# Hybrid SSM and attention layer, gated FFN, modulated attention and retention layer

A Trainium2 kernel in raw Bass, and a series of changes to it. Each change is traced through the code, then its result is given.

Weights arrive as 1024-column units: ScalarE copies each into `whi`, DVE subtracts to get `wlo`, and PE multiplies both parts with the split activations `gh` and `gl`. The rings `whi` and `wlo` hold `SPLIT = 4` units, and ScalarE and DVE work `LEAD = 4` units ahead of PE: the first split of `B_FF` that DVE issues after the 15 blocks of slots is unit `LEAD`. PE accumulates most weight products in PSUM banks 0 to 3 in two alternating groups, which DVE or ScalarE evacuates, while banks 4 to 7 mainly serve norms, state-space steps and attention. A `Fori` loop on each of ScalarE, DVE and PE runs most of the FFN groups, and the last group ends in the row norm for the second layer. Counting semaphores order everything between engines, among them `s_hi`, `s_lo`, `s_used` and `s_evac`.

## The inputs

The reference program's inputs, by name, type and shape:

~~~text
x: float32 [1, 256, 2048]
norm1_w: float32 [1, 2048]
w_in: float32 [1, 2048, 5648]
q_norm_w: float32 [1, 128]
k_norm_w: float32 [1, 128]
ssm_conv_w: float32 [1, 4, 1536]
ssm_conv_b: float32 [1, 1536]
dt_bias: float32 [1, 16]
a_log: float32 [1, 16]
d_skip: float32 [1, 16]
ssm_norm_w: float32 [1, 1024]
w_out: float32 [1, 2048, 2048]
norm2_w: float32 [1, 2048]
w_up: float32 [1, 2048, 11264]
ffn_conv_w: float32 [1, 3, 11264]
ffn_conv_b: float32 [1, 11264]
w_down: float32 [1, 5632, 2048]
c_2: float32 [1, 2048]
norm_gain_2: float32 [1, 2048]
w_ada_2: float32 [1, 2048, 6144]
b_ada_2: float32 [1, 6144]
w_in_2: float32 [1, 2048, 7168]
w_out_2: float32 [1, 2048, 2048]
ret_decay_logit_f_2: float32 [1, 4]
ret_decay_logit_b_2: float32 [1, 4]
final_gain_2: float32 [2048]
~~~

## The kernel

This version passes the check below. Parts that the changes do not touch are left out, as marked.

~~~python
from contextlib import ExitStack
import concourse.bass as bass
from concourse import mybir
F32 = mybir.dt.float32
F32R = mybir.dt.float32r
ALU = mybir.AluOpType
ACT = mybir.ActivationFunctionType
AX_X = mybir.AxisListType.X
P = 128
S = 256
D = 2048
DT = D // P
EPS = 1e-6
SCALE = float(P) ** -0.5
HEADS = 8
SSM_HEADS = 16
FF_TILES = 44
FF_GROUPS = FF_TILES // 4
RET_HEADS = 4
RAW = 8
SPLIT = 4
LEAD = 4
B_IN, B_OUT, B_FF = 0, 11, 15
B_IN2 = B_FF + 3 * FF_GROUPS
B_OUT2 = B_IN2 + 14
BLOCKS = B_OUT2 + 4
G_IN, G_OUT, G_FF = 0, 11, 15
# ... lines 28 to 34 left out
OUT_TILES = [8, 9, 10, 11, 12, 13, 14, 15, 0, 1, 2, 3, 4, 5, 6, 7]
OUT_UNITS = ([(0, k) for k in range(6)] + [(1, k) for k in range(6)] + [(0, 6), (0, 7), (1, 6), (1, 7)]
             + [(2, k) for k in range(8)] + [(3, k) for k in range(8)])
def head_tile(low, high, h):
    return low + h if h < 4 else high + h - 4
X_PARTS = ((0, 2), (2, 4), (4, 8), (8, 12), (12, 16))
COLS = dict(norm1=16, norm2=16, ssm_norm=8, q_norm=1, k_norm=1, gain2=16, final=16, b_ada=48,
# ... lines 42 to 46 left out
N_PARAMS = _n
ADA_TILES = 3 * D // P
ADA_STEP = 6
def build(nc, xT, weights, w_dt, w_ada, c_rows, params, const1, const2, outT):
    ctx = ExitStack()
    with ctx:
# ... lines 53 to 62 left out
        def sem(name):
            return ctx.enter_context(nc.semaphore(name))
        X, _ = place("X", [P, DT, S])
# ... lines 66 to 101 left out
        SQY = [buf[:, :, :, :].rearrange("p a b s -> p (a b) s") for buf in (PTS1, SB1)]
        YB = VS1[:, :, :, :].rearrange("p a b s -> p a (b s)")
# ... lines 104 to 112 left out
        TH, _ = place("TH", [P, 8, S], offset=area)
# ... lines 114 to 121 left out
        SQR = c2[:, 2:4, :, :]
        SQX4, _ = place("SQX4", [P, 2, 4, S], offset=ada_at)
        PS = ctx.enter_context(nc.psum_tensor("PS", [P, 8, 512], F32))
        def col(name, i=0, n=1):
            return prm[:, AT[name] + i:AT[name] + i + n]
        own = PS[:, 4:8, 0:S]
        rcol = small[:, 228:232].rearrange("p (k c) -> p k c", k=2)
        SQUARES, SUMS = (0, 4, 8, 15), (0, 3, 6, 7)
        late_par = ((G_IN2 - 1) % 2, (G_OUT2 + 3) % 2)
        def near_tile(k, t):
            return CG[:, t, :] if k == 2 else SQX4[:, 1, t, :]
        TURNS = (3, 5, 7, 9, 11, 13, 15)
        def spread(k):
            return PS[:, 2 * late_par[k - 2] + 1, 0:S]
        def acc_tiles(par):
            return PS[:, 2 * par:2 * par + 2, :].rearrange("p b (t s) -> p (b t) s", t=2)
# ... lines 138 to 146 left out
        s_ready = sem("s_ready")
        s_sq, s_sum, s_ss, s_root, s_rb = (sem("s_sq"), sem("s_sum"), sem("s_ss"), sem("s_root"), sem("s_rb"))
        s_dve, s_act = sem("s_dve"), sem("s_act")
        s_base, s_tap, s_silu = sem("s_base"), sem("s_tap"), sem("s_silu")
        s_fbase, s_ftap, s_fsilu, s_prod, s_ah, s_al = (sem("s_fbase"), sem("s_ftap"), sem("s_fsilu"),
                                                       sem("s_prod"), sem("s_ah"), sem("s_al"))
        s_wdth, s_wdtl, s_dtp = sem("s_wdth"), sem("s_wdtl"), sem("s_dtp")
        s_sp, s_spe, s_spl, s_la = sem("s_sp"), sem("s_spe"), sem("s_spl"), sem("s_la")
# ... lines 155 to 205 left out
            x = X[:, 0:4, :]
            pool.tensor_tensor(x, x, rb[:, :].unsqueeze(1).to_broadcast([P, 4, S]), ALU.mult).then_inc(s_pool, 1)
        @block.scalar
        def _(act):
            links = [0]
            def link(ins):
                links[0] += 1
                ins.then_inc(s_act, 1)
                act.wait_ge(s_act, links[0])
            def split(blk, j):
                blk, j = blk + j // RAW, j % RAW
                act.wait_ge(s_raw[j], blk * 16 + 16)
                act.wait_ge(s_used, blk * RAW + j + 1)
                act.activation(whi[:, j % SPLIT, :], raw[:, j, :], ACT.Copy).then_inc(s_hi, 1)
            def group(blk):
                for j in range(8):
                    split(blk, LEAD + j)
            def squares(k, c, buf):
                if k == 2 and c == 3:
                    act.wait_ge(s_al, FF_GROUPS)
                elif c >= 2:
                    act.wait_ge(s_sum, SUMS[k] + c - 1)
                if c < 3 or k < 2:
                    act.activation(buf[:, (c > 0) * 1, :, :], X[:, 4 * c:4 * c + 4, :], ACT.Square).then_inc(s_sq, 1)
                    return
                for t in range(4):
                    act.wait_ge(s_tile, 4 * (k - 2) + t + 1)
                    act.activation(near_tile(k, t), X[:, 12 + t, :], ACT.Square).then_inc(s_sq, 1)
                    if t == 0:
                        act.activation(small[:, 241:242], col("eps"), ACT.Sqrt).then_inc(s_warm, 1)
                    if k == 3 and t < 3:
                        gained(12 + t, SQUARES[k] + 4 + t)
            def gained(t, squared):
                act.wait_ge(s_sq, squared)
                act.activation(X[:, t, :], X[:, t, :], ACT.Copy, scale=col("final", t)).then_inc(s_gain, 1)
            def root(k, n):
                act.wait_ge(s_ss, k + 1)
                act.activation(rb[:, :], PS[:, 4, 0:S], ACT.Sqrt, bias=col("eps"), scale=1.0 / n).then_inc(s_root, 1)
            def column_root(k):
                act.wait_ge(s_ss, k + 1)
                act.activation(rcol[:, k - 2, :], PS[:, 2 * late_par[k - 2], 0:2], ACT.Sqrt, bias=col("eps"),
                               scale=1.0 / D).then_inc(s_rcol, 1)
            def scaled_hi(name, first, end):
                for t in range(first, end):
                    act.activation(gh[:, t, :], X[:, t, :], ACT.Copy, scale=col(name, t)).then_inc(s_gh, 1)
            act.dma_start(prm[:, :], params).then_inc(s_prm, 16)
# ... lines 252 to 274 left out
            def ssm_silu(g):
                act.wait_ge(s_tap, 12 * (g + 1))
                act.activation(U[:, 4 * g:4 * g + 4, 3:3 + S], conv_acc[:, :, :], ACT.Silu).then_inc(s_silu, 1)
            def gate_silu(buf, at, evac, signal):
                act.wait_ge(s_evac, evac)
                act.activation(buf[:, at:at + 4, :], buf[:, at:at + 4, :], ACT.Silu).then_inc(signal, 1)
            def head_squares(h):
                if h == 0:
# ... lines 283 to 286 left out
                q = head_tile(Q0, Q1, h)
                act.activation(PTS1[:, h % 2, :, :], QKVZ[:, q:q + 5:4, :], ACT.Square).then_inc(s_nsq, 1)
            def head_root(h):
                act.wait_ge(s_nr, h + 1)
                if h >= 2:
                    act.wait_ge(s_qk, 2 * h - 2)
                act.activation(SB1[:, h % 2, :, :], PS[:, 6 + h % 2, :].rearrange("p (c d) -> p c d", c=2), ACT.Sqrt,
                               bias=col("eps"), scale=1.0 / P).then_inc(s_nrt, 1)
            def attention(step, h, layer):
                H = layer * HEADS + h
                SB, PTS, VS = (SB2, PTS2, VS2) if layer else (SB1, PTS1, VS1)
# ... lines 298 to 309 left out
                if step == 3:
# ... lines 311 to 313 left out
                    act.activation(PTS[:, h % 2, :, :], PS[:, 5, :].rearrange("p (c d) -> p c d", c=2),
                                   ACT.Copy).then_inc(s_pts, 1)
                if step == 5 and layer == 0:
                    act.wait_ge(s_pv, H + 1)
                    if h < 4:
                        act.activation(QKVZ[:, Q0 + h, :], PS[:, 6, 0:S], ACT.Copy).then_inc(s_ahi, 1)
                    else:
                        act.activation(gh[:, 8 + h, :], PS[:, 6, 0:S], ACT.Copy).then_inc(s_ahi, 1)
                if step == 5 and layer == 1 and h >= 4:
                    act.wait_ge(s_gated, h + 1)
                    act.activation(gh[:, 8 + h, :], QB[:, ZA2 + h, :], ACT.Copy).then_inc(s_ahi, 1)
            def attention_slot(n, b, h0, layer):
                for h in range(h0, h0 + 4):
                    step = n - (b + 2 * (h - h0))
                    if 0 <= step < 6:
                        attention(step, h, layer)
            def converted(k, buf, a, b):
                src = a + 2 * k if k < 4 else b + 2 * (k - 4)
                act.activation(gh[:, 2 * k:2 * k + 2, :], buf[:, src:src + 2, :], ACT.Copy).then_inc(s_gh, 1)
            def slot1(n):
                if n < 4:
                    squares(0, n, SQX1)
                if n == 4:
                    act.wait_ge(s_wdt, 16)
                    act.activation(wdt_h[:, :], wdt_f[:, :], ACT.Copy).then_inc(s_wdth, 1)
                if n == 6:
                    root(0, D)
                g, j = n // 8 - 1, n % 8
                if 0 <= g < 3:
                    if j < 4:
                        ssm_base(g, j)
                    if j == 6:
                        ssm_silu(g)
                if n == 10:
                    act.wait_ge(s_sp, 1)
                    act.activation(DTW[:, 2, :], DTW[:, 1, :], ACT.Exp, scale=-1.0).then_inc(s_spe, 1)
                    act.activation(small[:, 168:169], col("a_log"), ACT.Exp).then_inc(s_spe, 1)
                if n == 11:
                    act.wait_ge(s_sp, 2)
                    act.activation(DTW[:, 4, :], DTW[:, 3, :], ACT.Ln).then_inc(s_spl, 1)
                if n == 20:
                    act.wait_ge(s_ac, 1)
                    act.activation(small[0:16, 256:512], PS[0:16, 7, S:2 * S], ACT.Copy).then_inc(s_at, 1)
                if n == 32:
                    act.wait_ge(s_crow, 16)
                    act.activation(c_act[:, :], c_act[:, :], ACT.Silu).then_inc(s_c, 1)
                if n == 33:
                    gate_silu(QKVZ, Z, G_IN + 4 + 2, s_z)
                if n == 41:
                    gate_silu(QKVZ, Z + 4, G_IN + 5 + 2, s_z)
                if 35 <= n < 35 + SSM_HEADS:
                    h = n - 35
                    act.wait_ge(s_e, 3 * h + 3)
                    act.activation(EM[:, h % 3, :, :], EM[:, h % 3, :, :], ACT.Exp).then_inc(s_ex, 1)
                for g in range(2):
                    if n == 53 + g:
                        act.wait_ge(s_yo, 16)
                        act.activation(SQY[g], QKVZ[:, Z + 4 * g:Z + 4 * g + 4, :], ACT.Square).then_inc(s_ysq, 1)
                    if n == 55 + g:
                        act.wait_ge(s_ysum, g + 1)
                        act.activation(YB[:, g, :], PS[:, 6 + g, 0:S], ACT.Sqrt, bias=col("eps"), scale=1.0 / 512
                                       ).then_inc(s_yrt, 1)
                for b, h0 in ((58, 0), (80, 4)):
                    h, odd = divmod(n - b, 2)
                    if not odd and 0 <= h < 4:
                        head_squares(h0 + h)
                    if not odd and 1 <= h < 5:
                        head_root(h0 + h - 1)
                if 0 <= n - (IN_SLOTS - 8) < 6:
# ... lines 383 to 399 left out
            def ffn_base(i, val):
                src, dst = (UV, CV) if val else (UG, CG)
                for t in range(4):
                    k = (i * 4 + t + (FF_TILES if val else 0)) * 4 + AT["ffn_conv"]
                    act.activation(dst[:, t, :], src[:, t, 2:2 + S], ACT.Identity, bias=prm[:, bass.ds(k, 1)],
                                   scale=prm[:, bass.ds(k + 3, 1)]).then_inc(s_fbase, 1)
            def ffn_silu(i):
                act.wait_ge(s_ftap, i * 16 + 8)
                act.activation(CG[:, :, :], CG[:, :, :], ACT.Silu).then_inc(s_fsilu, 1)
            def ffn_hi(i, hi=ah):
                act.wait_ge(s_prod, i + 1)
                act.activation(hi[:, :, :], CG[:, :, :], ACT.Copy).then_inc(s_ah, 1)
# ... lines 412 to 420 left out
            def ffn(i):
                blk = i * 3 + (B_FF - 1)
                grp = i * 6 + (G_FF - 4)
                split(blk, LEAD)
                ffn_silu(i - 1)
                for j in range(1, 4):
                    split(blk, LEAD + j)
                ffn_hi(i - 1)
                for j in range(4, 8):
                    split(blk, LEAD + j)
                split(blk + 1, LEAD)
                act.wait_ge(s_evac, grp + 3)
                ffn_base(i, False)
                for j in range(1, 8):
                    split(blk + 1, LEAD + j)
                split(blk + 2, LEAD)
                act.wait_ge(s_evac, grp + 4)
                ffn_base(i, True)
                for j in range(1, 8):
                    split(blk + 2, LEAD + j)
                    if i is last and j == 2:
                        ffn_silu(i)
                    if i is last and j == 5:
                        ffn_hi(i, ah2)
            last = FF_GROUPS - 1
            with act.Fori(1, last) as i:
                ffn(i)
            ffn(last)
            for d in range(4):
                if d < 3:
                    split(B_IN2 - 1, LEAD + 2 * d)
                    split(B_IN2 - 1, LEAD + 2 * d + 1)
                    act.wait_ge(s_evac, G_IN2 - 4 + d + 3)
                squares(2, d, SQX2)
            column_root(2)
            for t in range(DT):
                act.wait_ge(s_h, t + 1)
                act.activation(gh[:, t, :], TH[:, t % 8, :], ACT.Identity, bias=modT[:, t:t + 1]).then_inc(s_gh, 1)
                if t in TURNS:
                    split(B_IN2 - 1, LEAD + 6 + TURNS.index(t))
            act.dma_start(c2[:, :, :, :], const2).then_inc(s_c2, 16)
            def slot2(n):
# ... lines 463 to 475 left out
                for r in range(RET_HEADS):
# ... lines 477 to 483 left out
                    if step == 3:
                        act.wait_ge(s_or, r + 1)
                        if r >= 2:
                            act.wait_ge(s_rsum, r - 1)
                        act.activation(SQR[:, r % 2, :, :], QB[:, VR2 + 2 * r:VR2 + 2 * r + 2, :], ACT.Square
                                       ).then_inc(s_rsq, 1)
                    if step == 5:
# ... lines 491 to 523 left out
        def _(dve):
            links = [0]
            def link(ins):
                links[0] += 1
                ins.then_inc(s_dve, 1)
                dve.wait_ge(s_dve, links[0])
            def split(blk, j):
                blk, j = blk + j // RAW, j % RAW
                dve.wait_ge(s_hi, blk * RAW + j + 1)
                dve.tensor_tensor(wlo[:, j % SPLIT, :], raw[:, j, :], whi[:, j % SPLIT, :].bitcast(F32),
                                  ALU.subtract).then_inc(s_lo, 1)
            def group(blk):
                for j in range(8):
                    split(blk, LEAD + j)
            def finished(last, grp):
                dve.wait_ge(s_used, last + 1 + SPLIT)
                dve.wait_ge(s_evac, grp + 2)
            def add_to_x(last, grp, par, first):
                finished(last, grp)
                x = X[:, first:first + 4, :]
                dve.tensor_tensor(x, acc_tiles(par), x, ALU.add).then_inc(s_evac, 1)
            def scaled_lo(base, name, first, end):
                for t in range(first, end):
                    dve.wait_ge(s_gh, base + t + 1)
                    dve.scalar_tensor_tensor(gl[:, t, :], X[:, t, :], col(name, t), gh[:, t, :].bitcast(F32),
                                             ALU.mult, ALU.subtract).then_inc(s_gl, 1)
            def sum_chunk(k, c, buf):
                dve.wait_ge(s_sq, SQUARES[k] + c + 1)
                if c > 1:
                    dve.wait_ge(s_sum, SUMS[k] + c - 1)
                dve.tensor_tensor(buf[:, 0, :, :], buf[:, 0, :, :], buf[:, 1, :, :], ALU.add).then_inc(s_sum, 1)
            def fold(k, c, buf):
                dve.wait_ge(s_sum, SUMS[k] + c)
                link(dve.tensor_tensor(buf[:, 0, 0:2, :], buf[:, 0, 0:2, :], buf[:, 0, 2:4, :], ALU.add))
                dve.tensor_tensor(buf[:, 0, 0, :], buf[:, 0, 0, :], buf[:, 0, 1, :], ALU.add).then_inc(s_fold, 1)
            def near(k, t, buf, count):
                dve.wait_ge(s_sq, SQUARES[k] + 4 + t)
                dve.wait_ge(s_near, count)
                dve.wait_ge(s_fold, k + 1)
                dve.tensor_tensor(buf[:, 0, 0, :], buf[:, 0, 0, :], near_tile(k, t), ALU.add).then_inc(s_near, 1)
            def column_inverse(k):
                dve.wait_ge(s_rcol, k - 1)
                dve.reciprocal(rcol[:, k - 2, :], rcol[:, k - 2, :]).then_inc(s_icol, 1)
                dve.wait_ge(s_spread, k - 1)
            def inverse_root(k):
                dve.wait_ge(s_root, k + 1)
                dve.reciprocal(rb[:, :], rb[:, :]).then_inc(s_rb, 1)
# ... lines 571 to 580 left out
            def ssm_evac(g):
                finished(8 * (B_IN + g) + 7, G_IN + g)
                dve.wait_ge(s_rb, 1)
                dve.tensor_tensor(U[:, 4 * g:4 * g + 4, 3:3 + S], acc_tiles((G_IN + g) % 2),
                                  rb[:, :].unsqueeze(1).to_broadcast([P, 4, S]), ALU.mult).then_inc(s_evac, 1)
            def ssm_taps(g, t):
                w = 5 * (4 * g + t)
                dve.wait_ge(s_base, 4 * g + t + 1)
                for k in range(3):
                    if k:
                        dve.wait_ge(s_tap, 12 * g + 3 * t + k)
                    dve.scalar_tensor_tensor(conv_acc[:, t, :], U[:, 4 * g + t, 2 - k:2 - k + S],
                                             col("ssm_conv", w + 3 - k), conv_acc[:, t, :], ALU.mult, ALU.add
                                             ).then_inc(s_tap, 1)
            def land(g):
                finished(8 * (B_IN + g) + 7, G_IN + g)
                dve.tensor_tensor(QKVZ[:, 4 * (g - 3):4 * (g - 3) + 4, :], acc_tiles((G_IN + g) % 2),
                                  rb[:, :].unsqueeze(1).to_broadcast([P, 4, S]), ALU.mult).then_inc(s_evac, 1)
            W = [DTW[:, k, :] for k in range(6)]
            def dt_steps(n):
                if n == 10:
                    dve.wait_ge(s_dtp, 1)
                    link(dve.tensor_tensor(W[0][:, 0:S], PS[:, 5, 0:S], rb[:, :], ALU.mult))
                    dve.tensor_scalar(W[0][:, 0:S], W[0][:, 0:S], col("dt_bias"), None, ALU.add)
                    link(dve.tensor_copy(W[0][:, S:], col("decay", 0, 8)))
                    dve.scalar_tensor_tensor(W[1], W[0], -1.0, W[0], ALU.mult, ALU.max).then_inc(s_sp, 1)
                if n == 11:
                    dve.wait_ge(s_spe, 1)
                    dve.tensor_scalar(W[3], W[2], 1.0, None, ALU.add).then_inc(s_sp, 1)
                    dve.wait_ge(s_sp, 2)
                    link(dve.tensor_scalar(W[1], W[3], 1.0, None, ALU.is_equal))
                if n == 12:
                    link(dve.scalar_tensor_tensor(W[5], W[3], -1.0, W[1], ALU.add, ALU.add))
                    link(dve.reciprocal(W[5], W[5]))
                if n == 13:
                    dve.wait_ge(s_spl, 1)
                    link(dve.tensor_tensor(W[4], W[4], W[1], ALU.add))
                    link(dve.tensor_tensor(W[4], W[4], W[5], ALU.mult))
                if n == 14:
                    link(dve.tensor_tensor(W[4], W[4], W[2], ALU.mult))
                    link(dve.scalar_tensor_tensor(small[:, 248:256], W[0][:, S:], 0.0, W[4][:, S:], ALU.min, ALU.subtract))
                    link(dve.scalar_tensor_tensor(W[1][:, 0:S], W[0][:, 0:S], 0.0, W[4][:, 0:S], ALU.max, ALU.add))
                if n == 15:
                    dve.wait_ge(s_spe, 2)
                    dve.tensor_scalar(W[3][:, 0:S], W[1][:, 0:S], small[:, 168:169], -1.0, ALU.mult, ALU.mult).then_inc(s_la, 1)
                if n == 18:
                    dve.wait_ge(s_dtr, 1)
                    dve.tensor_copy(small[:, 16:48], PS[:, 5, 0:32]).then_inc(s_dts, 1)
                    dve.tensor_copy(small[:, 88:120], PS[:, 5, 32:64]).then_inc(s_dts, 1)
            NB = small[:, 176:224].rearrange("p (k h) -> p k h", k=3)
            def bias_steps():
                dve.wait_ge(s_ac, 1)
                dve.wait_ge(s_at, 1)
                dve.tensor_scalar(NB[:, 0, :], PS[:, 7, 0:16], -1.0, None, ALU.mult)
                link(dve.tensor_scalar(NB[:, 2, :], PS[:, 7, 16:32], -1.0, None, ALU.mult))
                dve.tensor_tensor(NB[:, 1, :], PS[:, 7, 32:48], NB[:, 0, :], ALU.add).then_inc(s_nb, 1)
            def spread_x(j):
                dve.wait_ge(s_xt, j + 1)
                if j == 0:
                    dve.wait_ge(s_dts, 2)
                for c in range(2):
                    dve.tensor_tensor(XD[:, c, P * j:P * j + P].rearrange("p (h d) -> p h d", h=2),
                                      PS[:, 4 + j % 2, P * c:P * c + P].rearrange("p (h d) -> p h d", h=2),
                                      small[:, 16 + 16 * c + 2 * j:18 + 16 * c + 2 * j].unsqueeze(2).to_broadcast([P, 2, 64]),
                                      ALU.mult).then_inc(s_xd, 1)
            def masked(g):
                dve.wait_ge(s_cb, g + 1)
                cb = PS[:, 6 + g, 0:3 * P].rearrange("p (k l) -> p k l", k=3)
                dve.tensor_tensor(CB[:, g, 0:3:2, :], cb[:, 0:3:2, :], tri.unsqueeze(1).to_broadcast([P, 2, P]), ALU.mult
                                  ).then_inc(s_cbm, 1)
                dve.tensor_copy(CB[:, g, 1, :], cb[:, 1, :]).then_inc(s_cbm, 1)
# ... lines 652 to 661 left out
            def weigh(h):
                dve.wait_ge(s_ex, h + 1)
                if h == 0:
                    dve.wait_ge(s_cbm, 4)
                dve.tensor_tensor(EM[:, h % 3, :, :], EM[:, h % 3, :, :], CB[:, h // 8, :, :], ALU.mult).then_inc(s_m, 1)
# ... lines 667 to 689 left out
            def attention(step, h, layer):
                H = layer * HEADS + h
                SB = SB2 if layer else SB1
                if step == 0:
# ... lines 694 to 698 left out
                    dve.wait_ge(s_sc, H + 1)
                    if not layer and h % 4 < 2:
                        dve.wait_ge(s_qk, 2 * h + 6)
                    if H >= 2:
# ... lines 703 to 709 left out
                if step == 1:
# ... lines 711 to 713 left out
                    for b in range(2):
                        dve.tensor_scalar(SB[:, h % 2, b, :], SB[:, h % 2, b, :], small[:, 8 + k + b:9 + k + b], None,
                                          ALU.mult).then_inc(s_pn, 1)
                if step == 5 and layer:
                    dve.wait_ge(s_pv, H + 1)
                    z = QB[:, ZA2 + h, :]
                    dve.tensor_tensor(z, PS[:, 6, 0:S], z, ALU.mult).then_inc(s_gated, 1)
                    if h >= 4:
                        dve.wait_ge(s_gated, h + 1)
                        dve.wait_ge(s_ahi, H - 3)
                        dve.tensor_tensor(gl[:, 8 + h, :], z, gh[:, 8 + h, :].bitcast(F32), ALU.subtract).then_inc(s_gl, 1)
                if step == 5 and not layer and h >= 4:
                    dve.wait_ge(s_ahi, h + 1)
                    dve.tensor_tensor(gl[:, 8 + h, :], PS[:, 6, 0:S], gh[:, 8 + h, :].bitcast(F32),
                                      ALU.subtract).then_inc(s_gl, 1)
            def attention_slot(n, b, h0, layer):
                for h in range(h0, h0 + 4):
                    step = n - (b + 2 * (h - h0))
                    if 0 <= step < 6:
                        attention(step, h, layer)
            def converted(k, before, buf, a, b):
                src = a + 2 * k if k < 4 else b + 2 * (k - 4)
                dve.wait_ge(s_gh, before + k + 1)
                dve.tensor_tensor(gl[:, 2 * k:2 * k + 2, :], buf[:, src:src + 2, :], gh[:, 2 * k:2 * k + 2, :].bitcast(F32),
                                  ALU.subtract).then_inc(s_gl, 1)
            def slot1(n):
                if 1 <= n < 4:
                    sum_chunk(0, n, SQX1)
                if n == 3:
                    fold(0, 3, SQX1)
                if n == 5:
                    dve.wait_ge(s_wdth, 1)
                    dve.tensor_tensor(wdt_l[:, :], wdt_f[:, :], wdt_h[:, :].bitcast(F32), ALU.subtract).then_inc(s_wdtl, 1)
                if n == 6:
                    inverse_root(0)
                    dve.wait_ge(s_rb, 1)
                    dve.wait_ge(s_ready, 1)
                g, j = n // 8 - 1, n % 8
                if 0 <= g < 3 and 1 <= j < 5:
                    ssm_taps(g, j - 1)
                dt_steps(n)
                if n == 21:
                    bias_steps()
                if 24 <= n < 32:
                    spread_x(n - 24)
                if n in (32, 33):
                    masked(n - 32)
                if 34 <= n < 34 + SSM_HEADS:
                    decay(n - 34)
                if 35 <= n < 35 + SSM_HEADS:
                    weigh(n - 35)
                if 38 <= n < 54 and n % 2 == 0:
                    ssm_out((n - 38) // 2)
                if n in (56, 57):
                    ssm_norm(n - 56)
                if n in (60, 62, 64, 66):
                    head_norm((n - 60) // 2)
                if n in (82, 84, 86, 88):
                    head_norm((n - 82) // 2 + 4)
                if 0 <= n - (IN_SLOTS - 8) < 6:
# ... lines 774 to 799 left out
            dve.memset(UV[:, :, 0:2], 0.0).then_inc(s_ready, 1)
            def ffn_evac(last, grp, par, dst):
                finished(last, grp)
                dve.tensor_tensor(dst[:, :, 2:2 + S], acc_tiles(par), rb[:, :].unsqueeze(1).to_broadcast([P, 4, S]),
                                  ALU.mult).then_inc(s_evac, 1)
# ... lines 805 to 814 left out
            def ffn_product(i):
                dve.wait_ge(s_fsilu, i + 1)
                dve.wait_ge(s_ftap, i * 16 + 16)
                dve.tensor_tensor(CG[:, :, :], CG[:, :, :], CV[:, :, :], ALU.mult).then_inc(s_prod, 1)
            def ffn_lo(i, hi=ah, lo=al):
                dve.wait_ge(s_ah, i + 1)
                dve.tensor_tensor(lo[:, :, :], CG[:, :, :], hi[:, :, :].bitcast(F32), ALU.subtract).then_inc(s_al, 1)
            for j in range(8):
                split(B_FF, LEAD + j)
# ... lines 824 to 836 left out
            for t in range(4):
                ffn_taps(0, True, t)
            last = FF_GROUPS - 1
            def ada_tile(i, k):
                dve.wait_ge(s_adaw[k % 2], i * (16 * ADA_STEP // 2) + (16 * (k // 2 + 1) - 16 * ADA_STEP // 2))
                w = ada_w[:, k % 2, :]
                dve.scalar_tensor_tensor(w, w, 1.0, c_act[:, :], ALU.mult, ALU.mult,
                                         accum_out=modT[:, bass.ds(i * ADA_STEP + (k - ADA_STEP), 1)]).then_inc(s_ada, 1)
            def ffn(i, ada=False):
# ... lines 846 to 848 left out
                for j in range(8):
                    split(blk, LEAD + j)
                    if j == 1:
                        ffn_product(i - 1)
                    if j == 5:
                        ffn_lo(i - 1)
                    if ada and j in (0, 3, 6):
                        ada_tile(i, j // 3)
                ffn_evac(unit + 7, grp, G_FF % 2, UG)
                for j in range(8):
                    split(blk + 1, LEAD + j)
                    if 2 <= j < 6:
                        ffn_taps(i, False, j - 2)
                    if ada and j in (0, 6, 7):
                        ada_tile(i, 3 + (0, 6, 7).index(j))
                ffn_evac(unit + 15, grp + 1, (G_FF + 1) % 2, UV)
                for j in range(8):
                    split(blk + 2, LEAD + j)
                    if i is last and j == 6:
                        ffn_lo(i, ah2, al2)
                    if j % 2:
                        add_to_x(unit + (16 + j), grp + (2 + j // 2), (G_FF + j // 2) % 2, 4 * (j // 2))
                    first = 0 if i is last else 2
                    if first <= j < first + 4:
                        ffn_taps(i, True, j - first)
                    if i is last and j == 4:
                        ffn_product(i)
            dve.wait_ge(s_c, 1)
            with dve.Fori(1, 1 + ADA_TILES // ADA_STEP) as i:
                ffn(i, True)
            for i in range(1 + ADA_TILES // ADA_STEP, FF_GROUPS):
                ffn(i)
            dve.wait_ge(s_ada, ADA_TILES)
            link(dve.tensor_tensor(modT[:, :], modT[:, :], col("b_ada", 0, 48), ALU.add))
            dve.scalar_tensor_tensor(modT[:, 16:32], modT[:, 16:32], 1.0, col("gain2", 0, 16), ALU.add, ALU.mult
                                     ).then_inc(s_mt, 1)
            def last_add(t):
                if t < 3:
                    dve.wait_ge(s_own, t + 1)
                else:
                    finished(8 * B_IN2 - 1, G_IN2 - 1)
                dve.tensor_tensor(X[:, 12 + t, :], own[:, t, :], X[:, 12 + t, :], ALU.add).then_inc(s_tile, 1)
# ... lines 891 to 899 left out
            last_add(1)
            dve.wait_ge(s_sq, SQUARES[2] + 3)
            link(dve.tensor_tensor(SQX2[:, 1, 0:2, :], SQX2[:, 1, 0:2, :], SQX2[:, 1, 2:4, :], ALU.add))
            link(dve.tensor_tensor(SQX2[:, 1, 0, :], SQX2[:, 1, 0, :], SQX2[:, 1, 1, :], ALU.add))
# ... lines 904 to 943 left out
            def retained(r):
                dve.wait_ge(s_ro, r + 1)
                dve.tensor_copy(QB[:, VR2 + 2 * r:VR2 + 2 * r + 2, :], PS[:, 6, :].rearrange("p (c d) -> p c d", c=2)
                                ).then_inc(s_or, 1)
# ... lines 948 to 975 left out
            for s in range(32):
# ... lines 977 to 979 left out
                if s in (13, 15, 23, 31):
# ... lines 981 to 985 left out
                    for t in range(4):
# ... lines 987 to 994 left out
                        dve.scalar_tensor_tensor(X[:, k, :], acc[:, t, :], modT[:, 32 + k:33 + k], X[:, k, :], ALU.mult,
                                                 ALU.add).then_inc(s_tile if c == 3 else s_part, 1)
                        if c == 3 and t in (1, 2):
                            near(3, t - 1, SQX4, 1 + t)
                    if c < 3:
# ... lines 1000 to 1011 left out
        def _(pe):
            def product(b, out, tiles, first, last, hi, lo, apart=False, ready=None):
                for half in range(2):
                    kt = tiles[half]
                    if ready is not None:
                        pe.wait_ge(s_gl, ready(kt))
                    for t in range(4):
# ... lines 1019 to 1021 left out
                        pe.matmul(out[:, t, :], whi[:, b, w], lo[:, kt, :], start=False, stop=False,
                                  skip_group_check=True)
                        mm = pe.matmul(out[:, t, :], wlo[:, b, w], hi[:, kt, :], start=False, stop=last and half == 1,
                                       skip_group_check=True)
                mm.then_inc(s_used, 1)
            def group(unit, j0, units, grp, par, hi, lo, need):
                pe.wait_ge(s_evac, grp + 1)
                for u in range(units):
                    pe.wait_ge(s_lo, unit + (u + 1))
                    if need is not None:
                        pe.wait_ge(s_gl, need(2 * u + 1))
                    product((j0 + u) % SPLIT, acc_tiles(par), (2 * u, 2 * u + 1), u == 0, u == units - 1, hi, lo)
            def last_pair(b, kts, first, unit, hi, lo):
                for t in range(4):
                    for u in range(2):
                        if t == 0:
                            pe.wait_ge(s_lo, unit + u + 1)
                        for half in range(2):
                            kt = kts[2 * u + half]
                            w = slice(512 * half + P * t, 512 * half + P * t + P)
                            pe.matmul(own[:, t, :], whi[:, b + u, w], hi[:, kt, :], start=first and u == 0 and half == 0,
                                      stop=False, skip_group_check=True)
                            pe.matmul(own[:, t, :], whi[:, b + u, w], lo[:, kt, :], start=False, stop=False,
                                      skip_group_check=True)
                            mm = pe.matmul(own[:, t, :], wlo[:, b + u, w], hi[:, kt, :], start=False,
                                           stop=(u == 1 and half == 1), skip_group_check=True)
                        if t == 3:
                            mm.then_inc(s_used, 1)
                    if t < 3:
                        mm.then_inc(s_own, 1)
            def column_squares(k, buf):
                at = PS[:, 2 * late_par[k - 2], 0:2]
                pe.wait_ge(s_near, 2 * (k - 1))
                tiles = range(1, 4) if k == 2 else range(2, 4)
                for n, src in enumerate([buf[:, 0, 0, :]] + [near_tile(k, t) for t in tiles]):
                    if n:
                        pe.wait_ge(s_sq, SQUARES[k] + 4 + tiles[n - 1])
                    for c in range(2):
                        mm = pe.matmul(at[:, c:c + 1], src[:, P * c:P * c + P], ones[:, 0:1], start=(n == 0 and c == 0),
                                       stop=(n == len(tiles)), skip_group_check=True)
                mm.then_inc(s_ss, 1)
# ... lines 1063 to 1068 left out
            def whole(blk, grp, par, need):
                group(blk * 8, 0, 8, grp, par, gh, gl, need)
            def stream_in(blk, grp, n, need):
                g, u = n // 8, n % 8
                if u == 0:
                    pe.wait_ge(s_evac, grp + g + 1)
                pe.wait_ge(s_lo, 8 * blk + n + 1)
                product(n % SPLIT, acc_tiles((grp + g) % 2), (2 * u, 2 * u + 1), u == 0, u == 7, gh, gl,
                        ready=need if g == 0 else None)
            def stream_out(blk, grp, s, base, last=False):
                g, u = OUT_UNITS[s]
                if u == 0:
                    pe.wait_ge(s_evac, grp + g + 1)
                pe.wait_ge(s_lo, 8 * blk + s + 1)
                pe.wait_ge(s_gl, base + (1 + u if u < 6 else 2 * u - 4))
                product(s % SPLIT, own if last else acc_tiles((grp + g) % 2), (2 * u, 2 * u + 1), u == 0,
                        u == 7 and not last, gh, gl, apart=last)
            def sum_squares(k, buf):
                pe.wait_ge(s_fold, k + 1)
                if k:
                    pe.wait_ge(s_root, k)
                pe.matmul(PS[:, 4, 0:S], ones, buf[:, 0, 0, :], start=True, stop=True).then_inc(s_ss, 1)
            pe.sem_inc(s_used, SPLIT)
            def attention(step, h, layer):
                H = layer * HEADS + h
                SB, PTS, VS = (SB2, PTS2, VS2) if layer else (SB1, PTS1, VS1)
# ... lines 1095 to 1128 left out
                if step == 5:
                    pe.wait_ge(s_pts, H + 1)
                    pe.wait_ge(s_vs, H + 1)
                    if layer and h:
                        pe.wait_ge(s_gated, h)
                    if not layer and h:
                        pe.wait_ge(s_ahi, h)
                        if h > 4:
# ... lines 1137 to 1140 left out
                    mm.then_inc(s_pv, 1)
            def attention_slot(n, b, h0, layer):
                for h in range(h0, h0 + 4):
                    step = n - (b + 2 * (h - h0))
                    if 0 <= step < 6:
                        attention(step, h, layer)
            def slot1(n):
                if n == 6:
                    pe.wait_ge(s_cst, 16)
                    sum_squares(0, SQX1)
                if n == 9:
                    pe.wait_ge(s_wdtl, 1)
                    for kt in range(DT):
                        w = slice(16 * kt, 16 * kt + P)
                        pe.matmul(PS[:, 5, 0:S], wdt_h[:, w], gh[:, kt, :], start=(kt == 0), stop=False)
                        pe.matmul(PS[:, 5, 0:S], wdt_h[:, w], gl[:, kt, :], start=False, stop=False)
                        mm = pe.matmul(PS[:, 5, 0:S], wdt_l[:, w], gh[:, kt, :], start=False, stop=(kt == DT - 1))
                    mm.then_inc(s_dtp, 1)
                if n == 18:
                    pe.wait_ge(s_la, 1)
                    for k, src in enumerate((W1, W3)):
                        for c in range(2):
                            mm = pe.transpose(PS[:, 5, 32 * k + 16 * c:32 * k + 16 * c + 16], src[0:16, P * c:P * c + P],
                                              ident[0:16, 0:16])
                    mm.then_inc(s_dtr, 1)
                if n == 20:
                    pe.wait_ge(s_dts, 2)
                    for c in range(2):
                        pe.matmul(PS[:, 7, 16 * c:16 * c + 16], tri, LA[:, c, :], start=True, stop=True)
                    pe.matmul(PS[:, 7, 32:48], ones, LA[:, 0, :], start=True, stop=True)
                    for c in range(2):
                        mm = pe.matmul(PS[0:16, 7, S + P * c:S + P * c + P], LA[:, c, :], tri, start=True, stop=True)
                    mm.then_inc(s_ac, 1)
                if 24 <= n < 32:
                    j = n - 24
                    pe.wait_ge(s_silu, 2)
                    if j >= 2:
                        pe.wait_ge(s_xd, 2 * j - 2)
                    for c in range(2):
                        mm = pe.transpose(PS[:, 4 + j % 2, P * c:P * c + P], U[:, j, 3 + P * c:3 + P * c + P], ident)
                    mm.then_inc(s_xt, 1)
                if n in (32, 33):
                    g = n - 32
                    pe.wait_ge(s_silu, 3)
# ... lines 1185 to 1213 left out
                for b, h0 in ((60, 0), (82, 4)):
                    h, odd = divmod(n - b, 2)
                    if not odd and 0 <= h < 4:
                        h += h0
                        pe.wait_ge(s_nsq, h + 1)
# ... lines 1219 to 1228 left out
            LA = small[:, 88:120].rearrange("p (c h) -> p c h", c=2)
# ... lines 1230 to 1239 left out
            def down(i, unit, grp, hi=ah, lo=al):
                pe.wait_ge(s_al, i + 1)
                for d in range(4 if hi is ah else 3):
                    group(unit + 2 * d, 2 * d, 2, grp + d, (G_FF + d) % 2, hi, lo, None)
            with pe.Fori(1, FF_GROUPS) as i:
                whole(i * 3 + (B_FF - 1), i * 6 + (G_FF - 4), G_FF % 2, need_ff)
                whole(i * 3 + B_FF, i * 6 + (G_FF - 3), (G_FF + 1) % 2, need_ff)
                down(i - 1, i * 24 + 8 * (B_FF + 1), i * 6 + (G_FF - 2))
            down(FF_GROUPS - 1, 8 * (B_IN2 - 1), G_IN2 - 4, ah2, al2)
            last_pair(2, range(4), True, 8 * B_IN2 - 2, ah2, al2)
            column_squares(2, SQX2)
# ... lines 1251 to 1290 left out
            for s in range(30):
                stream_out(B_OUT2, G_OUT2, s, before + DT, last=OUT_UNITS[s][0] == 3)
                slot2(IN2_SLOTS + s)
            last_pair(2, range(12, 16), False, 8 * B_OUT2 + 30, gh, gl)
            column_squares(3, SQX4)
def _units(w):
    k, n = w.shape
    return w.reshape(k // 256, 2, P, n // 512, 512).transpose(3, 0, 2, 1, 4).reshape(n // 512, k // 256, P, 1024)
def _out_units(w):
    u = _units(w)
    return [u[g, OUT_TILES[2 * k] // 2][None] for g, k in OUT_UNITS]
def _cols(v):
    return v.reshape(-1, P).T
def kernel(**inputs):
# ... lines 1305 to 1326 left out
    def rows(v):
        return np.broadcast_to(v.reshape(1, -1), (P, v.size))
# ... lines 1329 to 1352 left out
    for name, v in dict(xT=xT, weights=weights, w_dt=w_dt, w_ada=w_ada, c_rows=c_rows, params=params, const1=const1,
                        const2=const2).items():
        arrays[name] = np.ascontiguousarray(v)
        args.append(nc.dram_tensor(name, v.shape, mybir.dt.from_np(arrays[name].dtype), kind="ExternalInput").ap())
    outT = nc.dram_tensor("outT", (P, DT, S), F32, kind="ExternalOutput").ap()
# ... lines 1358 to 1362 left out
~~~

## The check

Each version is built for the chip and then run in the instruction-level simulator with its race detector on. The run must end, and the outputs must be finite and agree with the reference within bounds. A version can fail by a data race (a PSUM bank conflict among them), a semaphore race, a deadlock, NaN or inf, wrong values, a read of memory that it has not written, or a refusal by the build. The simulator fills memory that was never written with NaN and refuses most reads of bytes that still belong to an earlier tile.

## Change 1, to the kernel above

~~~diff
--- before.py
+++ after.py
@@ -351,7 +351,7 @@
                 if n == 11:
                     act.wait_ge(s_sp, 2)
                     act.activation(DTW[:, 4, :], DTW[:, 3, :], ACT.Ln).then_inc(s_spl, 1)
-                if n == 20:
+                if n == 19:
                     act.wait_ge(s_ac, 1)
                     act.activation(small[0:16, 256:512], PS[0:16, 7, S:2 * S], ACT.Copy).then_inc(s_at, 1)
                 if n == 32:
@@ -438,9 +438,9 @@
                 ffn_base(i, True)
                 for j in range(1, 8):
                     split(blk + 2, LEAD + j)
-                    if i is last and j == 2:
+                    if i is last and j == 4:
                         ffn_silu(i)
-                    if i is last and j == 5:
+                    if i is last and j == 7:
                         ffn_hi(i, ah2)
             last = FF_GROUPS - 1
             with act.Fori(1, last) as i:
~~~

ScalarE copies `PS[0:16, 7, S:2 * S]` into `small` in slot 19 instead of 20, and the last FFN group's `ffn_silu` and `ffn_hi` come two splits later. Two things are to be checked: whether PE can raise `s_ac` without any work that ScalarE issues after its slot-19 wait, and whether the splits now ahead of `ffn_silu` and `ffn_hi` need nothing DVE issues after `ffn_product` or `ffn_lo` begins waiting.

PE raises `s_ac` in slot 20 after `pe.wait_ge(s_dts, 2)`. DVE raises `s_dts` in slot 18, after PE's `s_dtr`, which follows `s_la` from DVE's slot 15. This chain takes from ScalarE `s_spe` (slot 10), `s_spl` (slot 11) and the `ssm_base` calls of slots 16 and 17, for the `ssm_taps` of DVE slots 17 and 18. With `LEAD = 4`, DVE's splits reach unit 22 in slot 18, and so do ScalarE's; PE uses no unit past 20. All of it lies ahead of the slot-19 wait.

In the last group, i = 10, PE uses units 368 to 375 in `down(i - 1, ...)`, and ScalarE's split at j waits for use of unit 368 + j. Unit 372 needs DVE's split at j = 0 and `s_evac` 76 from `add_to_x` at j = 1. Unit 375 needs the split and the `add_to_x` at j = 3, which brings `s_evac` to 77. `ffn_product` first waits at j = 4 and `ffn_lo` at j = 6, so both moved calls are reached and release them.

Verdict: it passes the check.

Result: the version passed the check.

## Change 2, to the kernel above

~~~diff
--- before.py
+++ after.py
@@ -230,7 +230,7 @@
                     return
                 for t in range(4):
                     act.wait_ge(s_tile, 4 * (k - 2) + t + 1)
-                    act.activation(near_tile(k, t), X[:, 12 + t, :], ACT.Square).then_inc(s_sq, 1)
+                    act.activation(buf[:, 1, t, :], X[:, 12 + t, :], ACT.Square).then_inc(s_sq, 1)
                     if t == 0:
                         act.activation(small[:, 241:242], col("eps"), ACT.Sqrt).then_inc(s_warm, 1)
                     if k == 3 and t < 3:
@@ -336,7 +336,7 @@
                 if n == 4:
                     act.wait_ge(s_wdt, 16)
                     act.activation(wdt_h[:, :], wdt_f[:, :], ACT.Copy).then_inc(s_wdth, 1)
-                if n == 6:
+                if n == 5:
                     root(0, D)
                 g, j = n // 8 - 1, n % 8
                 if 0 <= g < 3:
~~~

`squares` writes its per-tile results to `buf[:, 1, t, :]` instead of `near_tile(k, t)`, and ScalarE calls `root(0, D)` in slot 5 instead of 6. Two things are to be checked: whether `near` and `column_squares` read, for `k == 2`, the tiles that `squares` writes, and whether PE can raise `s_ss` in `sum_squares` without any work that ScalarE issues after `root`.

For `k == 2`, `near` and `column_squares` read `near_tile(k, t)`, which is `CG[:, t, :]`. The squares now go to `SQX2[:, 1, t, :]`, so those readers would find FFN products: wrong sums. For `k == 3` both names mean the same bytes. `root(0, D)` waits for `s_ss` 1; `sum_squares(0, SQX1)` waits for `s_fold` 1, skips `s_root`, and that fold uses squares of slots 0 to 3. No wait inside it names work behind `root`.

The new destination breaks first. `squares(2, 2, SQX2)` writes all of `SQX2[:, 1, :, :]` and will raise `s_sq` to 11. `squares(2, 3, SQX2)` then waits for `s_al` 11, from `ffn_lo`, and `s_tile` 1, from `last_add`, which for t < 3 waits only for `s_own`. DVE's `dve.wait_ge(s_sq, SQUARES[2] + 3)` stands after `last_add(1)`, so neither semaphore carries the earlier square's completion.

ScalarE's issue order alone does not either. The t = 0 square overwrites the same half unordered: a data race. `near` needs `s_sq` 12, raised by this very write, so the stale `CG` is met later.

Verdict: it fails with a data race.

Result: the version failed with a data race.

~~~text
RaceCondition: Single-core race (core 0)
WRITE(SQX2_83) without proper synchronization with prior op WRITE(SQX2_83) which is Activation instruction #651, but this WRITE is only synchronized with Activation instructions through #648.
Prior Instruction I-1397 : ACT Activation wait:S[s_sum]>=7 out=[dt.float32@SQX2_83_set+1024:[[2048, 128], [1, 1024]]] in=[dt.float32@X_49_set+2048:[[4096, 128], [1, 1024]], 0, 1, 0] func=ActivationFunctionType.Square  update:S[s_sq]++1
Current Instruction I-1400 : ACT Activation wait:S[s_tile]>=1 out=[dt.float32@SQX2_83_set+1024:[[2048, 128], [1, 256]]] in=[dt.float32@X_49_set+3072:[[4096, 128], [1, 256]], 0, 1, 0] func=ActivationFunctionType.Square  update:S[s_sq]++1
~~~

## Change 3, to the kernel above

~~~diff
--- before.py
+++ after.py
@@ -1156,14 +1156,14 @@
                         pe.matmul(PS[:, 5, 0:S], wdt_h[:, w], gl[:, kt, :], start=False, stop=False)
                         mm = pe.matmul(PS[:, 5, 0:S], wdt_l[:, w], gh[:, kt, :], start=False, stop=(kt == DT - 1))
                     mm.then_inc(s_dtp, 1)
-                if n == 18:
+                if n == 17:
                     pe.wait_ge(s_la, 1)
                     for k, src in enumerate((W1, W3)):
                         for c in range(2):
                             mm = pe.transpose(PS[:, 5, 32 * k + 16 * c:32 * k + 16 * c + 16], src[0:16, P * c:P * c + P],
                                               ident[0:16, 0:16])
                     mm.then_inc(s_dtr, 1)
-                if n == 20:
+                if n == 19:
                     pe.wait_ge(s_dts, 2)
                     for c in range(2):
                         pe.matmul(PS[:, 7, 16 * c:16 * c + 16], tri, LA[:, c, :], start=True, stop=True)
~~~

PE issues the transposes of `W1` and `W3` in slot 17 instead of 18, and the `LA` matmuls into `PS[:, 7]` in slot 19 instead of 20. Two things are to be checked: whether DVE can raise `s_la` in slot 15 without units that PE uses after its slot-17 wait, and whether DVE can raise `s_dts` twice in slot 18 without units that PE uses after its slot-19 wait.

DVE raises `s_la` in slot 15 from results of its slots 10 to 14; from PE these take `s_dtp`, of slot 9. With `LEAD = 4` DVE's splits reach unit 19 there. ScalarE's split of unit 19 waits for `s_used` 20, and `pe.sem_inc(s_used, SPLIT)` supplies four, so sixteen used units suffice: 0 to 15. Before its slot-17 wait PE has gone through unit 17. The wait is met. Bank 5 is free by then as well, because `link` made DVE wait for its slot-10 read of `PS[:, 5, 0:S]` before `s_la`.

DVE raises `s_dts` twice in slot 18, after `s_dtr`, which PE now gives in slot 17. Its splits reach unit 22, whose ScalarE half waits for `s_used` 23, that is for unit 18. PE has used unit 18 before its slot-19 wait. The count 2 needs both `tensor_copy` calls finished, so `LA`, the view `small[:, 88:120]`, is complete when the matmuls read it. Bank 7 lies outside the accumulators of `acc_tiles`, which are banks 0 to 3.

Verdict: it passes the check.

Result: the version passed the check.

## Change 4, to the kernel above

~~~diff
--- before.py
+++ after.py
@@ -221,9 +221,7 @@
                 for j in range(8):
                     split(blk, LEAD + j)
             def squares(k, c, buf):
-                if k == 2 and c == 3:
-                    act.wait_ge(s_al, FF_GROUPS)
-                elif c >= 2:
+                if c >= 2:
                     act.wait_ge(s_sum, SUMS[k] + c - 1)
                 if c < 3 or k < 2:
                     act.activation(buf[:, (c > 0) * 1, :, :], X[:, 4 * c:4 * c + 4, :], ACT.Square).then_inc(s_sq, 1)
~~~

In `squares`, the case `k == 2 and c == 3` no longer waits for `s_al` at `FF_GROUPS` and instead takes the general wait for `s_sum` at `SUMS[k] + c - 1`. Two things are to be checked: whether `s_sum` reaches `SUMS[2] + 2` without depending on the squares behind that wait, and whether the remaining waits order the write of `CG` after the last `ffn_lo` has read it.

`SUMS = (0, 3, 6, 7)` gives `k == 2` a single increment of `s_sum`, from 6 to 7, for chunk 1. Chunk 2 is added by two `link(...)` calls on `SQX2[:, 1, ...]`, and `link` raises `s_dve`. The wait for c = 3 now asks for `SUMS[2] + 2`, which is 8. The eighth increment is the first of `k == 3`, and `sum_chunk` issues it only after `s_sq` reaches `SQUARES[3] + 2` = 17. ScalarE has raised `s_sq` to 8 + 3 = 11; counts 12 to 15 are the four squares behind this wait.

So ScalarE holds at `s_sum` 8 with 7 given. DVE goes on to `near` for k = 2, t = 0, which waits for `s_sq` 8 + 4 = 12 and finds 11. Each waits for the other, and the circle is closed.

The write of `CG` still waits for `s_tile` 1. `last_add` waits for `s_own`, which PE raises in `last_pair` after `down(FF_GROUPS - 1, ...)` has waited for `s_al` 11. That orders it after the last `ffn_lo`; only the count is at fault.

Verdict: it deadlocks.

Result: the version deadlocked.

~~~text
DeadlockException: Deadlock detected!
simulate(): machine quiescent with 40 timeline(s) still parked — deadlock:
  Core 0: DVE waits for ACT, ACT waits for DVE.
  The program has branches, so an instruction said to be still to come may never run.
  Core 0: DVE is stuck at I-3710 (EventSemaphore, just before kernel.py:561): s_sq (Sem127) is 11 and must be >= 12. ACT I-1400 (Activation, kernel.py:231) would add 1, but comes 1 instruction 
~~~
